# A change to a kernel

A Trainium2 kernel in raw Bass. Each change is traced through the code before it is run; then its result is given, and at the end why.

## The inputs

From the reference program:

~~~python
D_MODEL = 1024
BATCH = 1
SEQ = 512
DEPTH = 2
MLA_HEADS = 8
MLA_Q_LORA = 256
MLA_KV_LORA = 128
MLA_NOPE = 64
MLA_ROPE = 32
MLA_V = 64
MLA_WIDTH = MLA_HEADS * MLA_V
DIFF_HEADS = 4
DIFF_HEAD_DIM = 64
DIFF_WIDTH = DIFF_HEADS * 2 * DIFF_HEAD_DIM
DIFF_ROT = DIFF_HEAD_DIM // 4
ROPE_THETA = 500000.0
Q_BLOCK = 128
DEEPNORM_ALPHA = (2 * DEPTH) ** 0.25
DEEPNORM_BETA = (8 * DEPTH) ** -0.25
LN_EPS = 1e-5
RMS_EPS = 1e-6
IN_SPLITS = (MLA_Q_LORA, MLA_KV_LORA, MLA_ROPE, MLA_WIDTH,
             DIFF_WIDTH, DIFF_WIDTH, DIFF_WIDTH, DIFF_WIDTH, 2 * D_MODEL)
IN_COLS = sum(IN_SPLITS)
SSM_WIDTH = 512
SSM_GROUP = 16
SSM_GROUPS = SSM_WIDTH // SSM_GROUP
SSM_STATE = 64
LOG_DT_MIN = math.log(1e-3)
LOG_DT_MAX = math.log(1e-1)
ATTN_HEADS = 8
HEAD_DIM = 64
ATTN_WIDTH = ATTN_HEADS * HEAD_DIM
D_FF = 2816
FFN_RES = 0.5
N_SUB = 3
IN_WIDTH = SSM_WIDTH + 3 * ATTN_WIDTH + ATTN_HEADS + 2 * D_MODEL
_drawn_inputs = setup_inputs
def setup_inputs(seed=0):
    out = dict(first_inputs(seed))
    for name, value in second_inputs(seed + 1).items():
        if name != "x":
            out[name + "_2"] = value
    return out
def setup_inputs(seed=0):
    import zlib
    import numpy as np
    out = dict(_drawn_inputs(seed))
    spreads = {}
    factors = {'g_q': 8.0,
     'w_q_up': 3.417,
     'g_kv': 8.0,
     'w_kv_up': 3.075,
     'diff_lambda': 2.829,
     'g_diff': 8.0,
     'w_branch_a': 3.06,
     'b_merge': 8.0,
     'mod_b_2': 2.9,
     'norm_pre_2': 4.306,
     'norm_post_2': 5.621,
     'ssm_a_re_2': 200.0,
     'ssm_a_im_2': 65.64,
     'ssm_log_dt_2': 80.832,
     'ssm_b_re_2': 118.52,
     'ssm_b_im_2': 114.736,
     'ssm_c_re_2': 126.632,
     'ssm_c_im_2': 125.856}
    for name, (base, spread) in spreads.items():
        noise = np.random.default_rng([zlib.crc32(name.encode()), seed]).standard_normal(out[name].shape)
        drawn = base * np.exp(spread * noise) if base else spread * noise
        out[name] = __import__('jax').numpy.asarray(drawn.astype(out[name].dtype))
    for name, factor in factors.items():
        out[name] = (out[name] * factor).astype(out[name].dtype)
    return out
~~~

## The kernel

This version passes the check below. Parts that the changes do not touch are left out, as marked.

~~~python
import math
import numpy as np
import concourse.bass as bass
from concourse import mybir
from contextlib import ExitStack
F32 = mybir.dt.float32
F32R = mybir.dt.float32r
ALU = mybir.AluOpType
ACT = mybir.ActivationFunctionType
AX = mybir.AxisListType
P = 128
D = 1024
T = 512
DEPTH = 2
KT = D // P
TT = T // P
HA, QL, KVL, NOPE, ROPE, VH = 8, 256, 128, 64, 32, 64
# ... lines 18 to 26 left out
C_KR = QL + KVL
C_GA = C_KR + ROPE
C_QD = C_GA + AW
C_KD = C_QD + DW
C_VD = C_KD + DW
C_GB = C_VD + DW
C_G = C_GB + DW
RING = 4
BLK = 1024
SW, SG, SN, SP_ = 512, 16, 16, 64
NG = SW // SG
# ... lines 38 to 45 left out
CH = 8
NC = T // CH
# ... lines 48 to 56 left out
def rotary_table(rot, places, offsets):
    half = rot // 2
# ... lines 59 to 68 left out
def constants():
    ca, sa, ra = rotary_table(ROPE, P, [NOPE])
    cd, sd, rd = rotary_table(ROT, P, [0, DH])
    mask = np.where(np.arange(P)[None, :] <= np.arange(P)[:, None], 0.0, -1e30).astype(np.float32)
# ... lines 73 to 79 left out
class Ring:
    def __init__(self, raw, hi, lo):
        self.raw, self.hi, self.lo = raw, hi, lo
    def signals(self, sem):
        own = Ring(self.raw, self.hi, self.lo)
        own.load = [sem(f"w_load{s}") for s in range(RING)]
        own.hi_done, own.lo_done, own.used = sem("w_hi_done"), sem("w_lo_done"), sem("w_used")
# ... lines 87 to 96 left out
def fetch(sp, ring, n, s, src):
# ... lines 98 to 100 left out
    dst = ring.raw[s][:, 0:k * c].rearrange("p (k c) -> p k c", k=k)
# ... lines 102 to 120 left out
def values(nc, pe, ring, b0, xh, xl, out, after=None):
# ... lines 122 to 142 left out
        last = nc.tensor.matmul(out[r, 0:P], weight, x[:, g * P:(g + 1) * P], start=start, stop=stop)
# ... lines 144 to 147 left out
        last = nc.tensor.matmul(out[:, g * P:(g + 1) * P], one_row, r, start=True, stop=True)
# ... lines 149 to 151 left out
        last = nc.tensor.matmul(out[:, t * P:(t + 1) * P], r[:, t:t + 1].broadcast_to([P, P]), ident, start=True, stop=True)
    return last
def first_block(nc, block, mem, consts, own, prev, after, bank, xT, xh, xl, l, w_in, g_q, w_q_up, g_kv, w_kv_up,
                diff_lambda, g_diff, w_branch_a, w_branch_b, b_merge, w_out, ln_gamma, ln_beta,
                lam_dram, c, mod_w, mod_cols, x_dram, tables, big):
    ident, rot_a, rot_d, rope_dram, ones, eps = consts
# ... lines 158 to 177 left out
    SG = mem("SG", [P, 2 * TT, T], F32)
# ... lines 179 to 230 left out
    B_QD, B_KD, B_UP, B_VD, B_GA, B_GB, B_F = 4, 8, 12, 16, 20, 24, 28
# ... lines 232 to 255 left out
    per = {B_VD: 2, B_VD + 1: 2, B_VD + 2: 2, B_VD + 3: 3, B_GA: 3, B_GA + 1: 2, B_GA + 2: 2}
# ... lines 257 to 262 left out
    FIRST_CH, HALF = 16, 8
# ... lines 264 to 268 left out
    before = [max((d for d in range(i) if slot_of[d] is not None and slot_of[d] == slot_of[i]), default=-1) for i in range(NCH)]
    load_at, at = [], 0
    for i in range(NCH):
# ... lines 272 to 274 left out
        first = B_VD + 2 if i < 3 else B_VD + 9 if i < FIRST_CH else B_GB + 8
        at = max(at, first if before[i] < 0 else chunk_at[before[i]] + 9)
# ... lines 277 to 287 left out
    def hold(label, b):
        turn[label] = (b, used[b])
        used[b] += 1
# ... lines 291 to 299 left out
    for label, b in (("sum_lat", 4), ("rkr", 6), ("root_q", 5), ("root_kv", 7)):
# ... lines 301 to 346 left out
    for i, label in enumerate(order):
# ... lines 348 to 354 left out
    for i, label in enumerate(order):
# ... lines 356 to 358 left out
    for label, b in ((("mod", NGR - 5), 4), (("mod", NGR - 4), 5), (("out", 4), 6), (("mod", NGR - 3), 7), (("out", 5), 4),
                     (("mod", NGR - 2), 5), (("out", 6), 6), (("out", 7), 7), (("mod", NGR - 1), 4), ("near", 0), ("mean", 1), ("square", 2),
                     ("rstd", 3), ("moved", 5)):
        hold(label, b)
    own.used, own.end, own.spreads, own.s_spread = used, B_END, 2 + HD, s_spread
# ... lines 364 to 366 left out
    def free(pe, label):
        b, k = turn[label]
        if k:
            pe.wait_ge(evac[b], k)
        elif prev is not None:
            pe.wait_ge(prev.evac[b], prev.used[b])
        return bank[b]
    def held(label):
        return bank[turn[label][0]]
    def read(ins, label):
        return ins.then_inc(evac[turn[label][0]], 1)
    def wait_read(eng, label):
        b, k = turn[label]
        eng.wait_ge(evac[b], k + 1)
# ... lines 381 to 389 left out
    def _(sp):
        def source(n):
            if n < B_UP:
                first = ([0, P, 2 * P, C_KR - NOPE] + [C_QD + m * P for m in range(4)] + [C_KD + m * P for m in range(4)])[n]
# ... lines 394 to 400 left out
            kind, m = filler(n)
            ap, first = {"ga": (w, C_GA), "gb": (w, C_GB), "g1": (w, C_G), "g2": (w, C_G + D),
                         "ba": (wba, 0), "bb": (wbb, 0), "out": (wo, 0)}[kind]
            return ap[:, :, first + m * P:first + (m + 1) * P]
        def modulation(i):
            slot, first = slot_of[i], i // 4 * 512
# ... lines 407 to 421 left out
        def half(h):
# ... lines 423 to 429 left out
        if prev is None:
            sp.dma_start(tables[:, :], big[:, :]).then_inc(s_tab, 16)
            for i in range(4):
                part = slice(i * 256, i * 256 + 256)
# ... lines 434 to 473 left out
    def _(pe):
# ... lines 475 to 506 left out
        nc.tensor.matmul(free(pe, "lam")[:, 0:4 * DH], ones[0:1, 3, :], lp[0:1, :], start=True, stop=True).then_inc(s_vect, 1)
# ... lines 508 to 517 left out
        def swap(i, src, rot, rows=slice(0, P)):
            out = free(pe, ("r", i))
            nc.tensor.matmul(out[rows, :], rot[rows, rows], src, start=True, stop=True).then_inc(s_rotated, 1)
        for s in range(4):
            n = B_QD + s
            product(free(pe, ("qd", s)), n, s, KT, xh, xl).then_inc(ring.used, 1)
            if s == 0:
# ... lines 525 to 527 left out
                token_sums(nc, b[:, 4:8], (sq[:, 2, :],), ones[:, 1, 0:1]).then_inc(s_sums, 1)
# ... lines 529 to 531 left out
            if s == 2:
                pe.wait_ge(s_root, 1)
                for i, label in enumerate(("root_q", "root_kv")):
                    spread(nc, free(pe, label), lat_r[:, 4 * i:4 * i + 4], ident).then_inc(s_spread, 1)
# ... lines 536 to 577 left out
        def fill(n):
            kind, m = filler(n)
# ... lines 580 to 584 left out
            product(free(pe, (kind, m)), n, n % 4, kt, x, x_lo).then_inc(ring.used, 1)
# ... lines 586 to 648 left out
        def sums_d(h):
            out = free(pe, ("sumd", h))
            pe.wait_ge(s_sqd, h + 1)
            token_sums(nc, out, (sqd[:, h, :],), ones[:, 1, 0:1]).then_inc(s_sums, 1)
        def root_d(h):
            out = free(pe, ("rootd", h))
            pe.wait_ge(s_root, 2 + h)
            spread(nc, out, head_r[:, 4 * h:4 * h + 4], ident).then_inc(s_spread, 1)
# ... lines 657 to 702 left out
        def tile_sums(m):
# ... lines 704 to 709 left out
            packed_sums(nc, square, lnq[m % 4][:, :], ones[:, 2, 0:32], m == 0, m == KT - 1).then_inc(
                s_stat if m == KT - 1 else s_lsq, 1)
        for m in range(4, KT):
# ... lines 713 to 715 left out
            for k in range(KT):
                if m == 4 and k == 2:
                    nc.tensor.matmul(free(pe, "near"), ones[:, 1, :], xT[:, 0, :], start=True, stop=True).then_inc(s_stat, 1)
# ... lines 719 to 725 left out
        packed_spread(nc, free(pe, "rstd"), lstd[:, :], ident).then_inc(s_spread, 1)
        pe.wait_ge(s_root, 3 + HD)
        packed_spread(nc, free(pe, "moved"), lmean[:, :], ident).then_inc(s_spread, 1)
    @block.scalar
    def _(act):
# ... lines 731 to 733 left out
        def copy(dst, label, src, scale=1.0):
            read(nc.scalar.activation(dst, src, ACT.Copy, scale=scale), label)
        if prev is None:
            for i in range(KT):
                act.wait_ge(s_xturn, i + 1)
                nc.scalar.activation(xh[:, i, :], held(("in", i)), ACT.Copy).then_inc(s_xhi, 1)
# ... lines 740 to 752 left out
        nc.scalar.activation(lat_r[:, :], held("sum_lat")[:, 0:8], ACT.Sqrt, bias=eps[:, 0:1]).then_inc(s_std, 1)
# ... lines 754 to 756 left out
        for q, dst, b0, scale in (("qd", QD, B_QD, DH ** -0.5), ("kd", KD, B_KD, 1.0)):
# ... lines 758 to 762 left out
        nc.scalar.activation(KTr[NOPE:QK, :, :], krT[NOPE:QK, None, :].broadcast_to([ROPE, HA, T]), ACT.Copy).then_inc(s_krb, 1)
# ... lines 764 to 782 left out
        for s in range(4):
            act.wait_ge(ring.used, B_GA + s + 1)
            nc.scalar.activation(SG[:, s, :], held(("ga", s))[:, :], ACT.Tanh, scale=0.5).then_inc(s_th, 1)
# ... lines 786 to 815 left out
        def root_of(h):
            act.wait_ge(s_sums, 3 + h)
            nc.scalar.activation(head_r[:, 4 * h:4 * h + 4], held(("sumd", h))[:, 0:4], ACT.Sqrt, bias=eps[:, 1:2]).then_inc(s_std, 1)
        def gate(n):
            kind, m = filler(n)
            act.wait_ge(ring.used, n + 1)
            if kind == "gb":
                nc.scalar.activation(SG[:, 4 + m, :], held((kind, m))[:, :], ACT.Tanh, scale=0.5).then_inc(s_th, 1)
# ... lines 824 to 868 left out
        nc.scalar.activation(lstd[:, :], lvar[:, :], ACT.Sqrt, bias=eps[:, 2:3]).then_inc(s_std, 1)
        for m in range(KT):
            act.wait_ge(s_norm, m + 1)
            nc.scalar.activation(xT[:, m, :], xT[:, m, :], ACT.Identity, bias=vcol[:, V_LB + m:V_LB + m + 1]).then_inc(s_final, 1)
            if after is not None:
                act.wait_ge(s_final, m + 1)
                nc.scalar.activation(xh[:, m, :], xT[:, m, :], ACT.Copy).then_inc(s_high, 1)
# ... lines 876 to 878 left out
    def _(dve):
# ... lines 880 to 925 left out
        for i, label in enumerate(("root_q", "root_q", "root_kv")):
# ... lines 927 to 1033 left out
        def taken(n):
            kind, m = filler(n)
# ... lines 1036 to 1058 left out
        for t in range(4):
            wait_read(dve, ("o", t))
            split_dve(nc, dve, step, YAh[:, t, :], YAl[:, t, :], SG[:, t, :]).then_inc(s_ya, 1)
# ... lines 1062 to 1181 left out
    "y_cross", "mean_ready", "root_ready", "root_spread", "tanh", "hidden", "m_in", "gate_out0",
    "gate_out1", "gate_in0", "gate_in1", "y_sum", "dve_step", "tables", "pre_std", "post_ready", "scaled", "new_mean",
    "h_high", "y_added", "out_turned", "out_written")
# ... lines 1185 to 1191 stand in the diff
    def __init__(self, nc, ctx, ring, tag, layer, mixer):
        Signals.__init__(self, nc, ctx, ring, tag)
        self.s = {x: self.sem(x) for x in SECOND_SIGNALS}
        self.s.update(mixer)
        self.since = {x: n * layer for x, n in MIXER_SIGNALS.items()}
        self.bank_used = None
# ... lines 1198 to 1204 stand in the diff
    GP = NG // 2
    V_MB, V_NP, V_NQ, V_FB, NV = 0, 72, 96, 120, 121
    vrow = mem("vrow2", [P, P], F32)
# ... lines 1208 to 1211 left out
    prow = mem("prow", [P, P], F32)
    pcol = mem("pcol", [P, 3, GP], F32)
    ldt = mem("ldt", [P, 2], F32)
# ... lines 1215 to 1237 left out
    mem.at = big
# ... lines 1239 to 1241 left out
    Cr, Ci = mem("Cr", [P, GP, 9, SG], F32), mem("Ci", [P, GP, 9, SG], F32)
    Kn = mem("Kn", [P, CH, P], F32)
    Btr, Bti = mem("Btr", [P, GP, P], F32), mem("Bti", [P, GP, P], F32)
    Mt = mem("Mt", [P, NG, P], F32)
# ... lines 1246 to 1251 left out
        return dict(over="vcol2", skip=64 * i) if i < 8 else dict(over="ones", skip=64 * i)
    small = {x: mem(x, [P, GP], mybir.dt.int32 if x == "ki" else F32, **home(x)) for x in places}
    small.update((x, mem(x, [P, GP], F32)) for x in ("rho", "u_r", "u_i", "v_r", "v_i"))
# ... lines 1255 to 1257 left out
    mem.at = big
    fwide = mem("fwide", [P, KT, P], F32, over="VT")
    fwh, fwl = mem("fwh", [P, KT, P], F32R, over="Kn"), mem("fwl", [P, KT, P], F32R, over="VT", skip=4 * KT * P)
    half = 4 * GP * NC
    T1r, T1i = mem("T1r", [P, GP, P], F32, over="Mt"), mem("T1i", [P, GP, P], F32, over="Mt", skip=4 * GP * P)
    ct = [mem(f"ct{i}", [P, GP, CH, SG], F32, over=x) for i, x in enumerate(("Btr", "Bti"))]
    ccol = mem("ccol", [P, 2, GP, SG], F32, over="Mt")
    crow = mem("crow", [P, 2, 4, 2, SP_], F32, over="Mt", skip=4096)
    z1, z2 = (mem(x, [P, GP, NC // 2], F32, over="Mt", skip=8192 + i * half // 2) for i, x in enumerate(("z1", "z2")))
    tt_ = [mem(f"tt{i}", [P, GP, P], F32, over="Btr", skip=i * 4 * GP * P) for i in range(2)]
    U = mem("U", [P, NG, NC], F32, over="us")
# ... lines 1269 to 1275 stand in the diff
    gtv = gt[:, :, :].rearrange("p t (c s) -> p t s c", s=CH)
    stg = [mem(f"stg{i}", [P, T], F32, over=x) for i, x in enumerate(("Br", "rstd"))]
    gr = [mem(f"gr{i}", [P, T], F32, over="us", skip=4 * T * i) for i in range(4)]
    PTr = [mem(f"PT2{i}", [P, TT, P], F32, over="Btr", skip=half + i * 16 * P) for i in range(2)]
    oh, ol = mem("oh", [P, 4, T], F32R, over="Cr"), mem("ol", [P, 4, T], F32R, over="Ci")
    MH, ML = mem("MH2", [P, KT, T], F32R, over="QT2"), mem("ML2", [P, KT, T], F32R, over="Mt")
# ... lines 1282 to 1286 left out
    def hold(label, b):
        turn[label] = (b, used[b])
        used[b] += 1
# ... lines 1290 to 1300 left out
    for label, b in (("sq0", 7), ("ysq0", 6), ("ycr0", 5), ("post0", 4), ("pre1", 7)):
# ... lines 1302 to 1324 left out
        hold(("g", f), f % 4 if f < NFA - 2 else f - NFA + 8)
    NI = HF * TT
    NS = NI // 2
# ... lines 1328 to 1340 stand in the diff
    for m in range(KT):
        for i, x in enumerate(("zv", "zg", "ab")):
            hold((x, m), 3 * (m % 2) + i)
    for m in range(KT):
        hold(("mo", m), m % 4)
    for label, b in (("sq1", 7), ("ysq1", 6), ("ycr1", 5), ("post1", 4), ("pre2", 7)):
# ... lines 1347 to 1356 left out
        for label, b in (("sq2", 7), ("ysq2", 6), ("ycr2", 5), ("post2", 4), ("pre3", 7)):
            hold(label, b)
    own.bank_used = used
# ... lines 1360 to 1367 left out
    def free(pe, label):
        b, k = turn[label]
        if k:
            pe.wait_ge(evac[b], k)
        elif prev is not None:
            pe.wait_ge(prev.evac[b], prev.bank_used[b])
        return bank[b]
    def held(label):
        return bank[turn[label][0]]
    def read(ins, label):
        return ins.then_inc(evac[turn[label][0]], 1)
    def wait_read(eng, label):
        b, k = turn[label]
        eng.wait_ge(evac[b], k + 1)
# ... lines 1382 to 1400 left out
    fin = [ffn_w_in[bass.ds(l, 1), i].rearrange("a (k p) c -> p (a k) c", p=P) for i in range(2)]
    fout = [ffn_w_out[bass.ds(l, 1), i].rearrange("a (k p) c -> p (a k) c", p=P) for i in range(2)]
    def rows(ap, layer):
        if len(ap.shape) == 3:
            return ap[bass.ds(layer, 1)].rearrange("a i (k c) -> (a i k) c", c=P)
        return ap[bass.ds(layer, 1)].rearrange("a (k c) -> (a k) c", c=P)
# ... lines 1407 to 1421 stand in the diff
                for b in range(4):
                    col = i * (2 * P) + (b // 2 * P + b % 2 * FF)
                    cols = bass.ds(col, P) if not isinstance(i, int) else slice(col, col + P)
# ... lines 1425 to 1458 left out
        for i, ap in enumerate((c_re, c_im)):
            for d in range(2):
                sp.dma_start(crow[:, i, :, d, :], ap[bass.ds(l, 1)].rearrange("a (t g) m p -> (g m) (a t) p", t=4)).then_inc(s["c_rows"], 16)
# ... lines 1462 to 1465 left out
        sp.dma_start(u_dram.rearrange("(t p) c -> p t c", p=P), us[:, :, :, :].rearrange("p t s c -> p t (s c)")).then_inc(s["u_out"], 16)
        for b in range(4):
            fetch(sp, ring, B_V + b, b, mix[:, 2 * b:2 * b + 2, M_V:M_V + SW])
        sp.wait_ge(s["u_out"], since["u_out"] + 16)
        uv = u_dram.rearrange("(g n) (s c) -> n s g c", n=SG, s=CH)
        for t in range(CH):
            sp.dma_start(U[t * SG:(t + 1) * SG, :, :], uv[:, t, :, :]).then_inc(s["u_in"], 16)
# ... lines 1473 to 1479 stand in the diff
        sp.wait_ge(s["m_cleared"], since["m_cleared"] + 1)
        sp.wait_ge(s["skip_added"], since["skip_added"] + 4)
        for i in range(4):
            taps(2 * i, 2 * i + 1)
            gate(10 + i)
        for f in (14, 15):
# ... lines 1486 to 1497 stand in the diff
            sp.wait_ge(*kept(f))
        for m in range(2, KT):
# ... lines 1500 to 1506 left out
            for v in range(2):
                sp.dma_start(gr[m % 2 * 2 + v][:, :], g_dram[2 * (KT - 1 - m) + v]).then_inc(s[f"gate_in{m % 2}"], 16)
# ... lines 1509 to 1521 left out
    def _(pool):
# ... lines 1523 to 1534 left out
        nc.gpsimd.memset(Mt[:, :, :].rearrange("p g c -> p (g c)"), 0.0).then_inc(s["m_cleared"], 1)
# ... lines 1536 to 1539 left out
    def _(pe):
# ... lines 1541 to 1543 left out
        def product(out, n, b, kt, x, x_lo, wait=None, off=0, k0=0, total=None, at=0):
            wh, wl = weights(n, b)
            total = total or kt
            for k in range(kt):
                if wait is not None:
                    pe.wait_ge(wait, at + k0 + k + 1)
# ... lines 1550 to 1553 left out
        def products(labels, n0, x, x_lo, at, banks=None):
            banks = banks or [free(pe, label) for label in labels]
            order = [(k, b) for k in range(KT - 2) for b in range(4)] + [(k, b) for b in range(4) for k in (KT - 2, KT - 1)]
            for k, b in order:
                if b == 0:
                    pe.wait_ge(s["h_split"], at + k + 1)
# ... lines 1560 to 1598 left out
        def turn_vectors(label, to):
            pe.wait_ge(to["vectors_in"], 64)
            nc.tensor.transpose(free(pe, label)[:, 0:NV], vrow[0:NV, :], ident[0:NV, 0:NV]).then_inc(to["vectors_turned"], 1)
        if prev is None:
            turn_vectors("vec", s)
        def ffn(sub):
# ... lines 1605 to 1619 left out
            for m in range(KT):
                pe.wait_ge(evac[m % 2], m // 2 + turn[f"out{sub}"][m % 2])
                for b in range(4):
                    n = 4 * m + (B_OF[sub] + b)
                    if sub == m == 0 and b == 2:
                        pe.wait_ge(s["dt_spread"], since["dt_spread"] + 1)
                        out = free(pe, "prow")
                        nc.tensor.transpose(out[:, 0:3 * GP], prow[0:3 * GP, :], ident[0:3 * GP, 0:3 * GP]).then_inc(s["vectors_turned"], 1)
# ... lines 1628 to 1636 left out
        for i, label in enumerate(("crow_r", "crow_i")):
# ... lines 1638 to 1644 left out
        pe.wait_ge(s["f_split"], since["f_split"] + 1)
# ... lines 1646 to 1664 left out
        for i in range(2):
            out = free(pe, ("kt", i))
            for j in range(4 * i, 4 * i + 4):
                o = out[:, j % 4 * P:(j % 4 + 1) * P]
                for a in (0, 2, 1, 3):
                    gp, h = a % 2 * 8 + j, a // 2
                    r, to = slice(h * SP_, h * SP_ + SP_), slice(32 * a, 32 * a + 32)
# ... lines 1672 to 1676 left out
        for i in range(8):
            src = (T1r, T1i)[i // 4]
# ... lines 1679 to 1688 left out
        for part, label in ((Btr, "xr"), (Bti, "xi")):
            for i in range(2):
                out = free(pe, (label, i))
                for g8 in range(8):
# ... lines 1693 to 1699 stand in the diff
        pe.wait_ge(s["cum_ready"], since["cum_ready"] + 1)
        for t in range(4):
            wait_read(pe, ("q", t))
# ... lines 1703 to 1715 left out
                nc.tensor.matmul(out[side][:, q * P:n], ident_r[:, :], mask_r[:, :], start=False, stop=True).then_inc(s["scores"], 1)
        def y_product(i):
            if i == 0:
# ... lines 1719 to 1732 stand in the diff
            out = free(pe, ("t", j))
            for k in range(q + 1):
                last = nc.tensor.transpose(out[:, k * P:(k + 1) * P], PX[j % 4][:, k * P:(k + 1) * P], ident[:, :])
# ... lines 1736 to 1748 left out
                        ins.then_inc(s["attended"], 1)
        scores(0)
        scores(1)
# ... lines 1752 to 1764 stand in the diff
            n = B_MG + 2 * m
            if m == 0:
                pe.wait_ge(s["z_split"], since["z_split"] + 4)
# ... lines 1768 to 1772 left out
        for m in range(KT):
            product(free(pe, ("mo", m)), B_MO + m, m % 4, KT, MH, ML, wait=s["merged"] if m == 0 else None, at=since["merged"]).then_inc(ring.used, 1)
        exit_norm(1)
        ffn(1)
        if after is None:
            for k in range(KT):
                pe.wait_ge(s["y_sum"], 8 * 2 + k + 1)
                to = free(pe, ("out", k))
# ... lines 1781 to 1784 left out
    def _(act):
# ... lines 1786 to 1797 left out
        def sqrt_table():
            nc.scalar.activation(warm[:, :], eps[:, 0:1], ACT.Sqrt).then_inc(s["tables"], 1)
        def take_y(i, m, src):
# ... lines 1801 to 1805 left out
            nc.scalar.activation(y[:, m, :], src, ACT.Identity, scale=post_s[:, i, m:m + 1]).then_inc(s["y_scaled"], 1)
            if i < EXITS:
                nc.scalar.activation((tot["ysq"] if into else ysq[m % 2])[:, :], src, ACT.Square, scale=post_s[:, i, m:m + 1]).then_inc(s["y_square"], 1)
# ... lines 1809 to 1811 left out
        def exit_norm(i):
            act.wait_ge(s["mean_ready"], i + 2 - E0)
            root(post_r, f"sq{i}")
            if i < EXITS:
                act.wait_ge(s["new_mean"], i + 1)
                nc.scalar.activation(pre_r, ms[:, :], ACT.Sqrt, bias=eps[:, 0:1]).then_inc(s["pre_std"], 1)
        def shift(i, k):
            to, at = stage(i)
            if k < KT - 1:
                act.wait_ge(to["scaled"], 7 * at + k + 1)
            else:
                wait_read(act, f"pre{i}")
            nc.scalar.activation(xh[:, k, :], th[k % 2][:, :], ACT.Identity, bias=modc[:, at, 0, k:k + 1]).then_inc(to["h_high"], 1)
# ... lines 1825 to 1827 left out
        def fetch_vectors(layer, to):
            for a, ap in ((V_MB, rows(mod_b, layer)), (V_NP, rows(norm_pre, layer)), (V_NQ, rows(norm_post, layer))):
                act.dma_start(vrow[a:a + ap.shape[0], :], ap).then_inc(to["vectors_in"], 16)
            act.dma_start(vrow[V_FB:V_FB + 1, :].rearrange("a (x h) -> a x h", h=HF),
                          forget_b[bass.ds(layer, 1)][:, None, :].broadcast_to([1, P // HF, HF])).then_inc(to["vectors_in"], 16)
# ... lines 1833 to 1885 left out
        for t in range(4):
            act.wait_ge(ring.used, B_U + t + 1)
            read(nc.scalar.activation(us[:, t, :, :], held(("u", t)).rearrange("p (c s) -> p s c", s=CH), ACT.Copy), ("u", t))
            hi(B_U + 4 + t)
        for q, dst, b0, scale in (("k", KTr, B_K, 1.0), ("q", QT, B_Q, 64 ** -0.5)):
            for t in range(4):
                act.wait_ge(ring.used, b0 + t + 1)
# ... lines 1893 to 1899 stand in the diff
        nc.scalar.activation(fl[0][:, :], fl[0][:, :], ACT.Exp, scale=-1.0).then_inc(s["f_exp"], 1)
        act.wait_ge(s["f_exp"], since["f_exp"] + 1)
        nc.scalar.activation(fl[0][:, :], fl[0][:, :], ACT.Ln, bias=ones[:, 3, 0:1]).then_inc(s["f_log"], 1)
# ... lines 1903 to 1909 left out
        def gate(f):
# ... lines 1911 to 1916 left out
            dst = buffer(f) if f < 12 else gr[(f // 2 + 1) % 2 * 2 + f % 2]
            read(nc.scalar.activation(dst[:, :], held(("g", f)), ACT.Tanh, scale=0.5), ("g", f))
            hi(B_G + 4 + f)
            if f < 12:
                wait_read(act, ("g", f))
                act.dma_start(g_dram[f], dst[:, :]).then_inc(kept(f)[0], 16)
# ... lines 1923 to 1928 left out
        for i in range(8):
            act.wait_ge(s["b_turned"], since["b_turned"] + i + 1)
            dst = (Btr, Bti)[i // 4]
            read(nc.scalar.activation(dst[:, i % 4 * 4:i % 4 * 4 + 4, :].rearrange("p g c -> p (g c)"), held(("bt", i)), ACT.Copy), ("bt", i))
        for f in range(2, NFA - 1):
# ... lines 1934 to 1944 stand in the diff
                nc.scalar.activation(gt[:, t - 1, :], gt[:, t - 1, :], ACT.Tanh, scale=math.sqrt(2 / math.pi)).then_inc(s["gelu_tanh"], 1)
        def exps(j):
            n = (place(j)[1] + 1) * P
# ... lines 1948 to 1952 left out
        def keep_pair(p):
            act.wait_ge(s["attended"], since["attended"] + 2 * p + 2)
            nc.scalar.activation(oh[:, p, :], held(("o", p)), ACT.Copy).then_inc(s["o_high"], 1)
# ... lines 1956 to 1959 left out
        for j in range(NI):
# ... lines 1961 to 1964 left out
            read(nc.scalar.activation(PTr[side][:, 0:q + 1, :],
                                      held(("t", j))[:, 0:(q + 1) * P].rearrange("p (k t) -> p k t", t=P), ACT.Copy), ("t", j))
            if side:
                g = j // 2
                for i in (2 * g + 4, 2 * g + 5):
                    if i < NI:
# ... lines 1971 to 1976 stand in the diff
            gelu(j)
        keep_pair(HF // 2 - 1)
# ... lines 1979 to 2004 left out
    def _(dve):
# ... lines 2006 to 2022 left out
        def take_vectors(layer, label, to, post):
            dve.wait_ge(to["vectors_turned"], 1)
# ... lines 2025 to 2028 left out
            V.tensor_tensor(flat[:, None, :], mod_cols[:, bass.ds(layer, 1), :], vcol[:, None, 0:MODC // P], ADD).then_inc(to["modulation"], 1)
            dve.wait_ge(to["modulation"], 1)
# ... lines 2031 to 2033 left out
            V.tensor_scalar(post[:, 2, :], post[:, 2, :], 0.5, None, MUL).then_inc(to["post_ready"], 1)
        if prev is None:
            take_vectors(l, "vec", s, post_s)
        def cross(i, m):
            dve.wait_ge(s["y_scaled"], 8 * i + m + 1)
            to = tot["ycr"] if m == 0 else ycr[m % 2]
            V.tensor_tensor(to[:, :], y[:, m, :], xT[:, m, :], MUL).then_inc(s["y_cross"], 1)
# ... lines 2041 to 2050 left out
        def entry_norm():
# ... lines 2052 to 2055 left out
            at = {}
# ... lines 2057 to 2067 left out
        def low(i, k):
            to, at = stage(i)
            dve.wait_ge(to["h_high"], 8 * at + k + 1)
            V.scalar_tensor_tensor(xl[:, k, :], th[k % 2][:, :], modc[:, at, 0, k:k + 1], xh[:, k, :].bitcast(F32), ADD, SUB).then_inc(to["h_split"], 1)
        def exit_norm(i):
# ... lines 2073 to 2088 left out
            at = {}
            def part(k):
# ... lines 2091 to 2096 left out
            def added(k):
                if k == KT - 1:
                    wait_read(dve, label)
                else:
                    dve.wait_ge(step.sem, at[k])
                V.tensor_tensor(xT[:, k, :], xT[:, k, :], y[:, k, :], ADD).then_inc(s["y_sum"], 1)
            def scaled(k):
                to, to_i = stage(i + 1)
                dve.wait_ge(s["y_sum"], 8 * i + k + 1)
                if k >= 2:
                    dve.wait_ge(to["h_split"], 8 * to_i + k - 1)
                ins = V.scalar_tensor_tensor(th[k % 2][:, :], xT[:, k, :], pre_s[:, to_i, k:k + 1], held(nxt), MUL, MUL)
                ins.then_inc(to["scaled"] if k < KT - 1 else evac[turn[nxt][0]], 1)
# ... lines 2110 to 2126 left out
            to, to_i = stage(i + 1)
            dve.wait_ge(to["h_split"], 8 * to_i + KT)
# ... lines 2129 to 2134 left out
        def prepare(m):
            if m == 0:
                dve.wait_ge(s["vectors_turned"], 2)
                read(V.tensor_copy(pcol[:, :, :].rearrange("p i g -> p (i g)"), held("prow")[:, 0:3 * GP]), "prow")
                wait_read(dve, "prow")
# ... lines 2140 to 2200 left out
        def ffn(sub):
            part = 2 * sub
# ... lines 2203 to 2206 left out
            def hidden(i):
                step.n = i * 2 + base
                for v in range(2):
# ... lines 2210 to 2216 left out
                    to = bass.ds(i * 2 + v, 1)
                    ts(HH[:, to, :], t[:, None, :], 0.5, MUL)
                    V.scalar_tensor_tensor(HL[:, to, :], t[:, None, :], 0.5, HH[:, to, :].bitcast(F32), MUL, SUB).then_inc(s["hidden"], 1)
            with nc.vector.Fori(0, FT // 2) as i:
# ... lines 2221 to 2227 stand in the diff
                    q = slice(32 * a, 32 * a + SG)
                    step.mark(V.tensor_tensor(dmat[q, :, :], dmat[q, :, :], ident[q, None, q].broadcast_to([SG, CH, SG]), MUL))
                for a in range(4):
                    ts(pick[32 * a:32 * a + 32, :], ident[32 * a:32 * a + 32, 32 * a:32 * a + HF], -1.0, MUL)
                step.done(dve, V.tensor_copy(ident_r[:, :], ident))
# ... lines 2233 to 2248 left out
        split_dve(nc, dve, step, fwh[:, :, :], fwl[:, :, :], fwide[:, :, :]).then_inc(s["f_split"], 1)
# ... lines 2250 to 2258 left out
        while k < NC:
# ... lines 2260 to 2262 left out
            if k < NC:
                cmul(f[c2], f[d2], f[a], f[b], f[a], f[b], f["w1"], f["w2"])
                a, b, c2, d2 = c2, d2, a, b
        for i, label in enumerate(("crow_r", "crow_i")):
# ... lines 2267 to 2273 stand in the diff
                    wait_read(dve, label)
                else:
                    step.done(dve, ins)
        full = [P, GP, CH, SG]
# ... lines 2278 to 2284 left out
        V.tensor_tensor(Cr[:, :, 0:CH, :], ta, tb, SUB).then_inc(s["c_powers"], 1)
# ... lines 2286 to 2313 left out
        V.tensor_copy(mask_r[:, :], mask).then_inc(s["cum_ready"], 1)
        for i in range(2):
            wait_read(dve, ("kt", i))
        for a in range(4):
            own = Kn[32 * a:32 * a + SG, :, P - SG:P]
            V.tensor_tensor(own, own, dmat[32 * a:32 * a + SG, :, :], ADD).then_inc(s["skip_added"], 1)
# ... lines 2320 to 2340 left out
        for i in range(2):
# ... lines 2342 to 2346 left out
            V.tensor_tensor(Xr[:, g, :], t1, t2, SUB).then_inc(s["states"], 1)
# ... lines 2348 to 2352 left out
        def gelu(j):
            t, what = divmod(j - 21, 2)
            if what == 0 and 0 <= t < 4:
                dve.wait_ge(s["gelu_square"], since["gelu_square"] + t + 1)
                ts(gt[:, t, :], gt[:, t, :], 0.044715, MUL, 1.0, ADD)
                V.tensor_tensor(gtv[:, t, :, :], gtv[:, t, :, :], ych[:, t, :, :], MUL).then_inc(s["gelu_arg"], 1)
            t -= 1
            if what == 0 and 0 <= t < 4:
                dve.wait_ge(s["gelu_tanh"], since["gelu_tanh"] + t + 1)
                stt(gtv[:, t, :, :], gtv[:, t, :, :], 1.0, ych[:, t, :, :], ADD, MUL)
                ts(zh[:, t, :], gt[:, t, :], 0.5, MUL)
                V.scalar_tensor_tensor(zl[:, t, :], gt[:, t, :], 0.5, zh[:, t, :].bitcast(F32), MUL, SUB).then_inc(s["z_split"], 1)
# ... lines 2365 to 2415 left out
class Memory:
    LINE = 256
    def __init__(self, nc, base, end):
        self.nc, self.at, self.end, self.place, self.tag, self.phase = nc, base, end, {}, "", 0
    def align(self):
        self.at += (self.phase - self.at) % self.LINE
    def __call__(self, name, shape, dtype, over=None, skip=0):
# ... lines 2423 to 2426 left out
        if over is None:
            at = self.at
            self.at += size
            assert self.at <= self.end, (name, self.at - self.end)
        else:
            at = self.place[over] + skip
        self.place[name] = at
        return self.nc.alloc_sbuf_tensor_at(name + self.tag, shape, dtype, offset=at)
def program(nc, out, arg):
    big_np, rope_np, lam_np = constants()
    rope_dram = nc.inline_tensor(rope_np, name="rotary")
# ... lines 2438 to 2440 left out
    with ctx:
        base = (nc.sbuf_base + 31) // 32 * 32
        size = (nc.sbuf_usable_end - base) // 32 * 32 - 64
        ctx.enter_context(nc.sbuf_tensor("arena", [P, size // 4], F32))
        mem = Memory(nc, base, base + size)
        bank = [ctx.enter_context(nc.psum_tensor(f"bank{b}", [P, T], F32))[:, :] for b in range(8)]
        tables = mem("tables_sb", [P, big_np.shape[1]], F32)
        ident, rot_a, rot_d, mask = (tables[:, i * P:(i + 1) * P] for i in range(4))
        ones = mem("ones", [P, 4, P], F32)
        mem.phase = mem.at % mem.LINE
        ring = Ring(*([mem(f"w_{kind}{s}", [P, BLK], dtype) for s in range(RING)]
                      for kind, dtype in (("raw", F32), ("hi", F32R), ("lo", F32R))))
        xT = mem("xT", [P, KT, T], F32)
        xh = mem("xh", [P, KT, T], F32R)
# ... lines 2455 to 2461 stand in the diff
        own = [Signals(nc, first_ctx, ring, f"_l{l}") for l in range(DEPTH)]
        block = work.enter_context(nc.Block())
        for l in range(DEPTH):
            mem.at, mem.tag = start, f"_l{l}"
            first_block(nc, block, mem, (ident, rot_a, rot_d, rope_dram, ones, eps), own[l], own[l - 1] if l else None,
# ... lines 2467 to 2469 left out
        mem.tag = ""
        numbers = [x.num for signals in own for x in signals.sems]
# ... lines 2472 to 2475 left out
        mem.at = start
        carried = (mem("fb", [P, 1], F32), mem("modc", [P, NSUB, 3, KT], F32), mem("pre_s", [P, NSUB, KT], F32),
                   mem("ms", [P, P], F32, over="tables_sb", skip=4 * P), [mem(f"post_s{i}", [P, NSUB, KT], F32) for i in range(DEPTH)])
        behind = mem.at
        second_ctx, work = ExitStack(), ExitStack()
        mixer = {x: second_ctx.enter_context(nc.semaphore(x)) for x in MIXER_SIGNALS}
        own = [SecondSignals(nc, second_ctx, ring, f"_s{l}", l, mixer) for l in range(DEPTH)]
# ... lines 2483 to 2489 stand in the diff
FIRST = ["w_in", "g_q", "w_q_up", "g_kv", "w_kv_up", "diff_lambda", "g_diff", "w_branch_a", "w_branch_b",
         "b_merge", "w_out", "ln_gamma", "ln_beta"]
SECOND = [x + "_2" for x in ("mod_b", "norm_pre", "norm_post", "ffn_w_in", "ffn_w_out", "mix_w_in",
                             "forget_b", "ssm_a_re", "ssm_a_im", "ssm_log_dt", "ssm_b_re", "ssm_b_im", "ssm_c_re",
                             "ssm_c_im", "ssm_d", "glu_w", "attn_w_out", "mix_w_out")]
# ... lines 2495 to 2509 left out
~~~

## The check

Each version is built for the chip and then run in the instruction-level simulator with its race detector on. The run must end, and the outputs must be finite and agree with the reference within bounds. A version can fail by a data race, a semaphore race, a deadlock, NaN or inf, wrong values, a read of memory that it has not written, or a refusal by the build. The simulator fills memory that was never written with NaN and refuses most reads of bytes that still belong to an earlier tile.

## Change 1, to the kernel above

~~~diff
--- before.py
+++ after.py
@@ -1185,7 +1185,7 @@
 MIXER_SIGNALS = dict(
     params_in=160, dt_spread=1, tanh_r=1, tanh_x=1, sines=2, r_ready=1, x_ready=1, angle_ready=1, c_rows=64,
     c_turned=2, b_powers=2, b_turned=8, c_powers=2, k_taps=2, m_cleared=1, u_out=16, u_in=128, injected=4, states=4,
-    chunk_out=4, y_out=128, y_in=16, gelu_square=4, gelu_arg=4, gelu_tanh=4, skip_added=4, z_split=4, f_split=1,
+    chunk_out=4, y_turned=4, gelu_square=4, gelu_arg=4, gelu_tanh=4, skip_added=4, z_split=4, f_split=1,
     f_logits=1, f_biased=1, f_exp=1, f_log=1, cum_ready=1, scores=HF * TT, maxima=HF * TT, probs=HF * TT,
     turned=HF * TT, attended=HF, o_high=HF // 2, merged=KT)
 class SecondSignals(Signals):
@@ -1198,7 +1198,7 @@
 def second_block(nc, block, mem, consts, own, prev, after, carried, out, bank, xT, xh, xl, l, mod_b, norm_pre,
                  norm_post, ffn_w_in, ffn_w_out, mix_w_in, forget_b, a_re, a_im, log_dt, b_re, b_im,
                  c_re, c_im, ssm_d, glu_w, attn_w_out, mix_w_out, mod_cols):
-    ident, mask, ones, eps, u_dram, y_dram, g_dram = consts
+    ident, mask, ones, eps, u_dram, g_dram = consts
     ring, evac, s, since = own.ring, own.evac, own.s, own.since
     EXITS = 2 if after is None else NSUB
     E0 = 0 if prev is None else 1
@@ -1269,7 +1269,7 @@
     Er, Ei = (mem(x, [P, GP, NC], F32, over="th0", skip=i * half) for i, x in enumerate(("Er", "Ei")))
     sa, sb = (mem(x, [P, GP // 2, NC], F32, over="Btr", skip=half + i * half // 2) for i, x in enumerate(("sa", "sb")))
     Zr, Zi, Xr = (mem(x, [P, GP, NC], F32, over="Btr", skip=i * half) for i, x in ((0, "Zr"), (2, "Zi"), (3, "Xr")))
-    Yc = mem("Yc", [P, NG, NC], F32, over="Kn")
+    Yt = mem("Yt", [P, CH, NG // 2, SG], F32, over="Kn")
     gt = mem("gt", [P, 4, T], F32, over="Kn")
     ych = mem("ych", [P, 4, CH, NC], F32, over="Bti")
     zh, zl = mem("zh", [P, 4, T], F32R, over="Bti"), mem("zl", [P, 4, T], F32R, over="Kn")
@@ -1328,13 +1328,15 @@
     YS = 2
     for f in range(NFA, NF):
         hold(("g", f), 7)
-    for j in range(2 * YS + 8):
+    for j in range(2 * YS + 16):
         hold(("t", j), 4)
     for i in range(4):
         hold(("y", i), 5)
+    for i in range(4):
+        hold(("yt", i), 5)
     for j in range(NI):
         hold(("s", j), j % 4)
-        if j >= 2 * YS + 8:
+        if j >= 2 * YS + 16:
             hold(("t", j), 4 + j % 2)
     for p in range(HF // 2):
         hold(("o", p), 6)
@@ -1407,15 +1409,16 @@
     @block.sync
     def _(sp):
         def parameters():
-            sp.dma_start(prow[0:GP, :], a_re[bass.ds(l, 1)].rearrange("a (g h) p -> (a g) (h p)", h=2)).then_inc(s["params_in"], 16)
-            sp.dma_start(prow[GP:2 * GP, :], a_im[bass.ds(l, 1)].rearrange("a (g h) p -> (a g) (h p)", h=2)).then_inc(s["params_in"], 16)
-            sp.dma_start(ldt[2 * GP:3 * GP, :], log_dt[bass.ds(l, 1)].rearrange("a (g h) -> (a g) h", h=2)).then_inc(s["params_in"], 16)
+            sp.dma_start(prow[0:GP, :].rearrange("g (h p) -> g h p", h=2), a_re[bass.ds(l, 1)].rearrange("a (h g) p -> (a g) h p", h=2)).then_inc(s["params_in"], 16)
+            sp.dma_start(prow[GP:2 * GP, :].rearrange("g (h p) -> g h p", h=2), a_im[bass.ds(l, 1)].rearrange("a (h g) p -> (a g) h p", h=2)).then_inc(s["params_in"], 16)
             for dst, ap in ((Br, b_re), (Bi, b_im)):
-                sp.dma_start(dst[:, :, :], ap[bass.ds(l, 1)].rearrange("a (g h) p n -> (h p) (a g) n", h=2)).then_inc(s["params_in"], 16)
+                for h in range(2):
+                    sp.dma_start(dst[h * SP_:(h + 1) * SP_, :, :], ap[bass.ds(l, 1), h * GP:(h + 1) * GP].rearrange("a g p n -> p (a g) n")).then_inc(s["params_in"], 16)
             with nc.allow_non_contiguous_dma(reason="eight columns and eight numbers"):
+                sp.dma_start(ldt[2 * GP:3 * GP, :], log_dt[bass.ds(l, 1)].rearrange("a (h g) -> (a g) h", h=2)).then_inc(s["params_in"], 16)
                 sp.dma_start(fw[:, :, :], mix[:, :, M_F:M_F + HF]).then_inc(s["params_in"], 16)
             for a in range(4):
-                own = ssm_d[bass.ds(l, 1)].rearrange("a (q j h m) -> a q j h m", q=2, j=CH, h=2)[:, a % 2, :, a // 2, :]
+                own = ssm_d[bass.ds(l, 1)].rearrange("a (h q j m) -> a h q j m", h=2, q=2, j=CH)[:, a // 2, a % 2, :, :]
                 sp.dma_start(dmat[32 * a:32 * a + SG, :, :], own.broadcast_to([SG, CH, SG])).then_inc(s["params_in"], 16)
         def ffn(sub):
             def hidden(i):
@@ -1473,7 +1476,7 @@
         def taps(*steps):
             for t in steps:
                 for a in range(4):
-                    to = Mt[t * SG:(t + 1) * SG, :, 0:(CH - t) * SG].rearrange("p (q j h) c -> p q j h c", q=2, h=2)[:, a % 2, :, a // 2, :]
+                    to = Mt[t * SG:(t + 1) * SG, :, 0:(CH - t) * SG].rearrange("p (h q j) c -> p h q j c", h=2, q=2)[:, a // 2, a % 2, :, :]
                     sp.dma_start(to, Kn[32 * a:32 * a + SG, :, t * SG:P]).then_inc(s["m_in"], 16)
         for f in range(10):
             gate(f)
@@ -1486,12 +1489,6 @@
             gate(f)
         for i in range(3):
             merge_block(i)
-        wait_read(sp, ("y", 3))
-        yv = y_dram.rearrange("(g m) (t c) -> m t g c", m=SG, t=CH)
-        for t in range(CH):
-            sp.dma_start(yv[:, CH - 1 - t, :, :], Yc[t * SG:(t + 1) * SG, :, :]).then_inc(s["y_out"], 16)
-        sp.wait_ge(s["y_out"], since["y_out"] + 16 * 8)
-        sp.dma_start(ych[:, :, :, :].rearrange("p t s c -> p t (s c)"), y_dram.rearrange("(t p) c -> p t c", p=P)).then_inc(s["y_in"], 16)
         for i in range(3, 10):
             merge_block(i)
         for f in (10, 11):
@@ -1693,7 +1690,7 @@
                     gp = 8 * i + g8
                     for h in range(2):
                         r = slice(h * SP_, (h + 1) * SP_)
-                        last = nc.tensor.matmul(out[r, g8 * NC:(g8 + 1) * NC], part[:, gp, r], U[:, 2 * gp + h, :], start=True, stop=True)
+                        last = nc.tensor.matmul(out[r, g8 * NC:(g8 + 1) * NC], part[:, gp, r], U[:, GP * h + gp, :], start=True, stop=True)
                 last.then_inc(s["injected"], 1)
         for f in range(3, NFA - 1):
             gate(f)
@@ -1719,14 +1716,27 @@
                 pe.wait_ge(s["m_in"], 16 * 32)
                 pe.wait_ge(s["states"], since["states"] + 4)
             out = free(pe, ("y", i))
-            for g8 in range(8):
-                g = 16 * (i // 2) + 2 * g8 + i % 2
-                r = slice(g % 2 * SP_, g % 2 * SP_ + SP_)
-                o = out[:, g8 * NC:(g8 + 1) * NC]
-                nc.tensor.matmul(o, Mt[:, g, :], U[:, g, :], start=True, stop=False)
-                nc.tensor.matmul(o, Cr[r, g // 2, 0:8, :].rearrange("p j m -> p (j m)"), Xr[r, g // 2, :], start=False, stop=False)
-                last = nc.tensor.matmul(o, Ci[r, g // 2, 0:8, :].rearrange("p j m -> p (j m)"), Zi[r, g // 2, :], start=False, stop=True)
+            for g4 in range(4):
+                o = [out[half * NC:(half + 1) * NC, g4 * P:(g4 + 1) * P] for half in range(2)]
+                at = [16 * half + 4 * i + g4 for half in range(2)]
+                for half, g in enumerate(at):
+                    nc.tensor.matmul(o[half], U[:, g, :], Mt[:, g, :], start=True, stop=False)
+                for x, to in ((Xr, Cr), (Zi, Ci)):
+                    for half in range(2):
+                        r = slice(half * SP_, half * SP_ + SP_)
+                        last = nc.tensor.matmul(o[half], x[r, 4 * i + g4, :], to[r, 4 * i + g4, 0:8, :].rearrange("p j m -> p (j m)"),
+                                                start=False, stop=x is Zi)
             last.then_inc(s["chunk_out"], 1)
+        def turn_y(i):
+            out = free(pe, ("yt", i))
+            half, first = i // 2, i % 2 * 8
+            r = slice(half * NC, (half + 1) * NC)
+            wait_read(pe, ("y", 3))
+            for j in range(CH):
+                t = CH - 1 - j
+                last = nc.tensor.transpose(out[:, t * NC:(t + 1) * NC],
+                                           Yt[r, j, first:first + 8, :].rearrange("p g m -> p (g m)"), ident[r, r])
+            last.then_inc(s["y_turned"], 1)
         def turn_probs(j):
             q = place(j)[1]
             pe.wait_ge(s["probs"], since["probs"] + j + 1)
@@ -1752,13 +1762,15 @@
         gate(NFA - 1)
         for g in range(NS):
             turn_probs(2 * g)
-            if g < YS + 4:
+            if g < YS + 8:
                 scores(g + 2)
             turn_probs(2 * g + 1)
-            if YS + 4 <= g < NS - 2:
+            if YS + 8 <= g < NS - 2:
                 scores(g + 2)
             if YS <= g < YS + 4:
                 y_product(g - YS)
+            if YS + 4 <= g < YS + 8:
+                turn_y(g - YS - 4)
             gate_parts(g)
             attend(g)
         for m in range(KT):
@@ -1893,7 +1905,7 @@
                 read(nc.scalar.activation(dst[:, t, :], held((q, t)), ACT.Copy, scale=scale), (q, t))
                 hi(b0 + 4 + t)
         act.wait_ge(s["f_logits"], since["f_logits"] + 1)
-        act.wait_ge(s["params_in"], since["params_in"] + 16 * 10)
+        act.wait_ge(s["params_in"], since["params_in"] + 16 * 12)
         nc.scalar.activation(fl[1][:, :], held("f")[:, :], ACT.Identity, bias=fb[:, :]).then_inc(s["f_biased"], 1)
         read(nc.scalar.activation(fl[0][:, :], held("f")[:, :], ACT.Abs, bias=fb[:, :]), "f")
         wait_read(act, "f")
@@ -1934,11 +1946,15 @@
             gate(f)
         def take_chunk(i):
             act.wait_ge(s["chunk_out"], since["chunk_out"] + i + 1)
-            read(nc.scalar.activation(Yc[:, 16 * (i // 2):16 * (i // 2) + 16, :].rearrange("p (g h) c -> p h g c", h=2)[:, i % 2], held(("y", i)).rearrange("p (g c) -> p g c", g=8), ACT.Copy), ("y", i))
+            read(nc.scalar.activation(Yt[:, :, 4 * i:4 * i + 4, :].rearrange("p j g m -> p g j m"),
+                                      held(("y", i)).rearrange("p (g j m) -> p g j m", g=4, j=CH), ACT.Copy), ("y", i))
+        def keep_y(i):
+            act.wait_ge(s["y_turned"], since["y_turned"] + i + 1)
+            read(nc.scalar.activation(ych[:, i, :, :], held(("yt", i)).rearrange("p (s c) -> p s c", s=CH), ACT.Copy), ("yt", i))
         def gelu(j):
             t, what = divmod(j - 20, 2)
             if what == 0 and 0 <= t < 4:
-                act.wait_ge(s["y_in"], since["y_in"] + 16)
+                wait_read(act, ("yt", 3))
                 nc.scalar.activation(gtv[:, t, :, :], ych[:, t, :, :], ACT.Square).then_inc(s["gelu_square"], 1)
             if what == 0 and 0 <= t - 1 < 4:
                 act.wait_ge(s["gelu_arg"], since["gelu_arg"] + t)
@@ -1971,6 +1987,8 @@
                         exps(i)
                 if YS <= g < YS + 4:
                     take_chunk(g - YS)
+                if YS + 4 <= g < YS + 8:
+                    keep_y(g - YS - 4)
                 f, ks = parts[g]
                 if KT - 1 in ks:
                     gate(f)
@@ -2221,7 +2239,7 @@
                 hidden(i)
             step.n = base + FT
             if sub == 0:
-                dve.wait_ge(s["params_in"], since["params_in"] + 16 * 10)
+                dve.wait_ge(s["params_in"], since["params_in"] + 16 * 12)
                 V.tensor_copy(prow[2 * GP:3 * GP, :].rearrange("g (h p) -> g h p", h=2),
                               ldt[2 * GP:3 * GP, :, None].broadcast_to([GP, 2, SP_])).then_inc(s["dt_spread"], 1)
                 for a in range(4):
@@ -2267,7 +2285,7 @@
             dve.wait_ge(s["c_turned"], since["c_turned"] + i + 1)
             for h in range(2):
                 r = slice(h * SP_, (h + 1) * SP_)
-                src = held(label)[r, :].rearrange("p (q h m) -> p q h m", h=2, m=SG)[:, :, h, :]
+                src = held(label)[r, :].rearrange("p (h q m) -> p h q m", h=2, m=SG)[:, h, :, :]
                 ins = V.tensor_copy(ccol[r, i, :, :], src)
                 if h:
                     read(ins, label)
@@ -2455,7 +2473,7 @@
         xl = mem("xl", [P, KT, T], F32R)
         mod_cols = mem("mod_cols", [P, DEPTH, MODC // P], F32)
         eps = mem("eps", [P, 4], F32)
-        u_dram, y_dram = (nc.dram_tensor(x, (SW, T), F32, kind="Internal").ap() for x in ("u_scratch", "y_scratch"))
+        u_dram = nc.dram_tensor("u_scratch", (SW, T), F32, kind="Internal").ap()
         g_dram = nc.dram_tensor("g_scratch", (12, P, T), F32, kind="Internal").ap()
         start = mem.at
         first_ctx, work = ExitStack(), ExitStack()
@@ -2483,7 +2501,7 @@
         block = work.enter_context(nc.Block())
         for l in range(DEPTH):
             mem.at, mem.tag = behind, f"_s{l}"
-            second_block(nc, block, mem, (ident, mask, ones, eps, u_dram, y_dram, g_dram), own[l], own[l - 1] if l else None,
+            second_block(nc, block, mem, (ident, mask, ones, eps, u_dram, g_dram), own[l], own[l - 1] if l else None,
                          own[l + 1] if l + 1 < DEPTH else None, carried, out, bank, xT, xh, xl, l, *(arg[x] for x in SECOND), mod_cols)
         work.close()
         second_ctx.close()
~~~

### Trace

1. Hunks in order.
   - `MIXER_SIGNALS`: drops `y_out` and `y_in`, adds `y_turned=4`, leaves `params_in=160`.
   - `consts`: loses `y_dram`.
   - `Yc` becomes `Yt [P, 8, 16, 16]` over `Kn`.
   - Banks: `t` labels stay on bank 4 up to j=19; `yt` 0..3 join bank 5.
   - `parameters()`: new group order, and Br/Bi split by half.
   - `taps`, `injected`, `ssm_d` and the `ccol` source: new group order.
   - SP: the y round trip through DRAM is removed.
   - PE: `y_product` is transposed, `turn_y` is new, the loop limits change.
   - ACT: `take_chunk`, `keep_y`, and a new wait in `gelu`.
   - Waits: `params_in` waits go from 16*10 to 16*12.
   - Program: the `y_scratch` tensor is gone.

2. Is the group map consistent? The new map is g = 16h + gp.
   - `U[:, GP * h + gp, :]` follows it.
   - Kn rows at 32a hold gp = 8*(a%2)+j and h = a//2. `taps` takes "(h q j)" at [a//2, a%2], so g = 16h+8q+j. For a=3, j=7 this is g=31 with gp=15, h=1.
   - `ssm_d` splits 512 as 2*2*8*16 with the same indices.
   - `ccol` takes columns "(h q m)", leaving q=16, so group 16h+q lands in half h.
   - `prow`, `ldt` and Br/Bi use (h g) or h*GP..(h+1)*GP. All agree.

3. Are the new DMA views legal? "(a g)" now merges a size-1 dimension whose stride is not 16 times the g stride. `fin`, which takes `ffn_w_in[bass.ds(l, 1), i]` and then "(a k)", merges the same kind of unequal stride: the layer stride spans two matrices. That form is already accepted. The strided `ldt` load has moved inside `allow_non_contiguous_dma`. Shapes match: [16,2,64] for `prow`, [64,16,16] for Br.

4. `y_product`, i=0, g4=0: groups 0 and 16, with outputs at partitions 0..63 and 64..127, columns 0..127. `U[:, g, :]` as stationary gives 64 output rows (chunks), and Mt gives 128 columns (j m). Xr with Cr and Zi with Ci contract 64 rows of half `r`. At i=3, g4=3 the groups are 15 and 31, gp=15.
   - Does `start=True` wipe an open sum? The Trainium skill's PSUM page says the clear covers the bank on the quadrants written. Half 0 uses quadrants 0-1 and half 1 uses 2-3, and each g4 finishes before the next starts. No open partial sum is cleared.
   - Do the two row halves collide? They write different quadrants, and the measured collision is per bank and quadrant. The older `kt` products also mix row halves in one bank at separate 32-partition outputs. Nothing found here.

5. `Yt` bytes: 8*16*16*4 = 8192, equal to `Yc`. `take_chunk(i)` waits for `chunk_out` and writes gp 4i..4i+3 for both halves, so i=0..3 fills all 16. `turn_y(0)` executes `wait_read(pe, ("y", 3))`. ACT evacuates the y labels in order, each after its wait, so the fourth read implies the earlier ones. Every byte has a writer before the PE reads it.

6. `turn_y(i)`: the input is 64 chunks by 8*16 = 128 channels, the identity block is `ident[r, r]`, the output [128, 64] sits at column (7-j)*64. For i=3, half=1 and first=8, so groups 24..31 and channels 384..511, which matches `ych[:, 3]`. The reversal `CH - 1 - j` equals the one the removed store used.

7. Could `keep_y` overwrite live data? `ych` is over Bti. With half=4096, Zi and Xr begin at Btr+8192 and Btr+12288, which is Bti if the two buffers are adjacent. `y_turned` follows, in PE order, the wait for y3's evacuation, so all products reading Xr and Zi are finished. Next, `gt` overwrites `Yt`: ACT's `wait_read(act, ("yt", 3))` comes after the last PE transpose. Both reuses are ordered.

8. Bank 5: y 0..3, yt 0..3, then odd t from j=21. On PE the y labels run at g=2..5, yt at 6..9, and t21 at g=10. ACT runs `take_chunk` at g=2..5, `keep_y` at 6..9, and t21 later. `gelu` starts at j=20, g=10, after `keep_y(3)`. `turn_y(0)` needs y3's read, made by ACT at g=5, which needs nothing from PE at g=6. No cycle. `scores` is issued between the turns for g<10 and after them from g=10; for g=6..9 both t labels are on bank 4 and the swap at 10 matches the new hold limit.

9. Removed semaphores: the printed waits on `y_out` and `y_in` go with their DMAs. `y_turned` gains 4 per layer, equal to its table value.

10. `params_in`, counted by DMA: 2 (`prow`) + 4 (Br/Bi halves) + 1 (`ldt`) + 1 (`fw`) + 4 (`dmat`) = 12, which is 192 per layer. Waits use `since["params_in"] + 16 * 12`. Is `since` right? The constructor has `self.since = {x: n * layer for x, n in MIXER_SIGNALS.items()}`, and the table still says `params_in=160`. The old count was 2+1+2+1+4 = 10, which is 160, so the entry fitted only the old code.

11. Run it. Layer 0: since=0, wait 192, value 192, all twelve landed. Layer 1: the semaphore is shared through `mixer`. It starts at 192 and ends at 384, but the wait is 160+192 = 352. That is met at 192+160, ten transfers of twelve. The Trainium skill's DMA page says completion is not FIFO per issuing engine, and with several DMAs on one semaphore an intermediate value does not tell which bytes landed. Both printed waits are affected, DVE's before it reads `ldt` and `dmat`, and ACT's before `fb`.

12. Could another line order it? Where `parameters()` is called is left out. In the printed lines DVE goes straight from the 352 wait to `prow[2 * GP:3 * GP, :]` from `ldt`, then multiplies `dmat`. If the transfers counted in issue order, the two missing would be `dmat` for a=2 and a=3. No other printed wait covers them.

13. Weighing. The data path, banks and shapes hold together. The stale table entry makes layer 1's waits 32 short on every schedule. Values could well come out right in simulated time, since the transfers have long finished, so the race detector is the likely reporter. The wait is met first; the reads of `ldt` and `dmat` come after it. The forecast is a semaphore race at the second layer's `params_in` wait, with a data race on `dmat` as the nearest alternative.

Verdict before the run: it fails with a semaphore race (chance of passing: 5 in 100).

### Result

The version passed the check.

## Why change 1 passed

A near version failed with a data race:

~~~text
PsumBankConflict: PSUM bank conflict (core 0): PE WRITE(bank5) and the earlier PE WRITE(bank5) both use PSUM bank 5, partitions 0-31, and nothing orders them: the earlier instruction is PE instruction #6661 and engine PE is only synchronized with PE instructions through #6647. PSUM collision: two Tensor Engine matmuls from different row tiles (stationary operands at SBUF partitions 0 and 64, tiling mode 64x64) write the same PSUM bank quadrant (partitions 0-63 and 0-63) without ordering. The PE array runs different row tiles of one tiling mode concurrently; on trn2 this is NRT error 1004 (PSUM_COLLISION) at 4 or more fp32 columns per matmul and silently wrong sums at 1-2 columns.
[cut]
~~~

From that version to this one (the hunks that bear on the fault; 2 others are left out):

~~~diff
--- before.py
+++ after.py
@@ -1410,13 +1410,14 @@
     def _(sp):
         def parameters():
-            sp.dma_start(prow[0:GP, :], a_re[bass.ds(l, 1)].rearrange("a (g h) p -> (a g) (h p)", h=2)).then_inc(s["params_in"], 16)
-            sp.dma_start(prow[GP:2 * GP, :], a_im[bass.ds(l, 1)].rearrange("a (g h) p -> (a g) (h p)", h=2)).then_inc(s["params_in"], 16)
-            sp.dma_start(ldt[2 * GP:3 * GP, :], log_dt[bass.ds(l, 1)].rearrange("a (g h) -> (a g) h", h=2)).then_inc(s["params_in"], 16)
+            sp.dma_start(prow[0:GP, :].rearrange("g (h p) -> g h p", h=2), a_re[bass.ds(l, 1)].rearrange("a (h g) p -> (a g) h p", h=2)).then_inc(s["params_in"], 16)
+            sp.dma_start(prow[GP:2 * GP, :].rearrange("g (h p) -> g h p", h=2), a_im[bass.ds(l, 1)].rearrange("a (h g) p -> (a g) h p", h=2)).then_inc(s["params_in"], 16)
             for dst, ap in ((Br, b_re), (Bi, b_im)):
-                sp.dma_start(dst[:, :, :], ap[bass.ds(l, 1)].rearrange("a (g h) p n -> (h p) (a g) n", h=2)).then_inc(s["params_in"], 16)
+                for h in range(2):
+                    sp.dma_start(dst[h * SP_:(h + 1) * SP_, :, :], ap[bass.ds(l, 1), h * GP:(h + 1) * GP].rearrange("a g p n -> p (a g) n")).then_inc(s["params_in"], 16)
             with nc.allow_non_contiguous_dma(reason="eight columns and eight numbers"):
+                sp.dma_start(ldt[2 * GP:3 * GP, :], log_dt[bass.ds(l, 1)].rearrange("a (h g) -> (a g) h", h=2)).then_inc(s["params_in"], 16)
                 sp.dma_start(fw[:, :, :], mix[:, :, M_F:M_F + HF]).then_inc(s["params_in"], 16)
             for a in range(4):
-                own = ssm_d[bass.ds(l, 1)].rearrange("a (q j h m) -> a q j h m", q=2, j=CH, h=2)[:, a % 2, :, a // 2, :]
+                own = ssm_d[bass.ds(l, 1)].rearrange("a (h q j m) -> a h q j m", h=2, q=2, j=CH)[:, a // 2, a % 2, :, :]
                 sp.dma_start(dmat[32 * a:32 * a + SG, :, :], own.broadcast_to([SG, CH, SG])).then_inc(s["params_in"], 16)
         def ffn(sub):
@@ -1476,5 +1477,5 @@
             for t in steps:
                 for a in range(4):
-                    to = Mt[t * SG:(t + 1) * SG, :, 0:(CH - t) * SG].rearrange("p (q j h) c -> p q j h c", q=2, h=2)[:, a % 2, :, a // 2, :]
+                    to = Mt[t * SG:(t + 1) * SG, :, 0:(CH - t) * SG].rearrange("p (h q j) c -> p h q j c", h=2, q=2)[:, a // 2, a % 2, :, :]
                     sp.dma_start(to, Kn[32 * a:32 * a + SG, :, t * SG:P]).then_inc(s["m_in"], 16)
         for f in range(10):
@@ -1690,5 +1691,5 @@
                     for h in range(2):
                         r = slice(h * SP_, (h + 1) * SP_)
-                        last = nc.tensor.matmul(out[r, g8 * NC:(g8 + 1) * NC], part[:, gp, r], U[:, 2 * gp + h, :], start=True, stop=True)
+                        last = nc.tensor.matmul(out[r, g8 * NC:(g8 + 1) * NC], part[:, gp, r], U[:, GP * h + gp, :], start=True, stop=True)
                 last.then_inc(s["injected"], 1)
         for f in range(3, NFA - 1):
@@ -1722,7 +1723,7 @@
                     nc.tensor.matmul(o[half], U[:, g, :], Mt[:, g, :], start=True, stop=False)
                 for x, to in ((Xr, Cr), (Zi, Ci)):
-                    for half, g in enumerate(at):
-                        r = slice(g % 2 * SP_, g % 2 * SP_ + SP_)
-                        last = nc.tensor.matmul(o[half], x[r, g // 2, :], to[r, g // 2, 0:8, :].rearrange("p j m -> p (j m)"),
+                    for half in range(2):
+                        r = slice(half * SP_, half * SP_ + SP_)
+                        last = nc.tensor.matmul(o[half], x[r, 4 * i + g4, :], to[r, 4 * i + g4, 0:8, :].rearrange("p j m -> p (j m)"),
                                                 start=False, stop=x is Zi)
             last.then_inc(s["chunk_out"], 1)
@@ -2285,5 +2286,5 @@
             for h in range(2):
                 r = slice(h * SP_, (h + 1) * SP_)
-                src = held(label)[r, :].rearrange("p (q h m) -> p q h m", h=2, m=SG)[:, :, h, :]
+                src = held(label)[r, :].rearrange("p (h q m) -> p h q m", h=2, m=SG)[:, h, :, :]
                 ins = V.tensor_copy(ccol[r, i, :, :], src)
                 if h:
~~~

The likeliest break is `y_product`, where 64-row products share bank 5. In the near version the half came from `g % 2`, and `at = [16 * half + 4 * i + g4 ...]` gives both outputs the same parity. So g4=0 used stationary rows 0-63 and g4=1 rows 64-127, both writing partitions 0-63 (and again 64-127). The message reports exactly that kind of pair: row tiles 0 and 64, mode 64x64, partitions 0-63 twice. Which g4 its instruction belongs to is likely, not named. The full-height U/Mt products in between did not count as ordering.

Here `r = slice(half * SP_, half * SP_ + SP_)` ties row tile to output half: rows 0-63 write only partitions 0-63, rows 64-127 only 64-127. The regrouping g = 16h + gp puts each group's state in that half. The rule is stated by the message and by the Trainium skill's PSUM page.

The kernel before the change used `g % 2` too, but `g = 16 * (i // 2) + 2 * g8 + i % 2` kept one parity per bank fill, and `free` waits for evacuation between fills. `turn_y` changes row half only between i=1 and i=2, behind the same `free`.

The trace in hindsight. Steps 11 and 13 went wrong as a forecast. The arithmetic stands: `params_in=160` beside twelve transfers makes layer 1 wait for 352 of 384, and the passing version has this. The assumption was that the checker must report it; no printed line shows that, step 12 noted that the call site of `parameters()` is left out, and the run reported nothing. Why it stayed silent is not settled. Step 11 also says whole transfers, "ten of twelve"; the increments arrive per engine, so the count 352 can be reached with more than two transfers unfinished.

Step 4 closed the collision between the two halves, but never compared successive g4 trips into one quadrant. The printed `r` in `y_product`, independent of g4, would have closed it.

To carry over. When matmuls with 64-row operands are regrouped into one PSUM bank, list the row tile and output quadrants for every trip, and check that no quadrant gets two row tiles of one tiling mode without a wait or an explicit drain. A threshold that is short by the DMA page is a chip hazard where no other wait covers the transfers, but not proof that the simulator will report it.
